# A change to a kernel

A Trainium2 kernel in Tile. Each change is traced through the code before it is run; then its result is given, and at the end why.

## The inputs

From the reference program:

~~~python
D_MODEL = 1024
BATCH = 1
SEQ = 256
DEPTH = 2
N_A = DEPTH // 2
N_B = DEPTH - N_A
MEM_LEN = 256
MEM_HEADS = 4
MEM_HEAD_DIM = D_MODEL // 8
MEM_WIDTH = MEM_HEADS * MEM_HEAD_DIM
CONV_DIM = D_MODEL
CONV_WIDTH = 3
FOX_HEADS = 8
FOX_HEAD_DIM = D_MODEL // FOX_HEADS
FOX_WIDTH = FOX_HEADS * FOX_HEAD_DIM
D_FF = ((8 * D_MODEL // 3 + 255) // 256) * 256
Q_BLOCK = 128
RMS_EPS = 1e-6
NEG_INF = float(np.finfo(np.float32).min)
DEPTH_2 = 1
N_DIFF_HEADS = 4
DIFF_HEAD_DIM = 64
DIFF_WIDTH = N_DIFF_HEADS * 2 * DIFF_HEAD_DIM
N_MLA_HEADS = 4
MLA_NOPE_DIM = 128
MLA_ROPE_DIM = 64
MLA_QK_DIM = MLA_NOPE_DIM + MLA_ROPE_DIM
MLA_V_DIM = 128
MLA_Q_RANK = 384
MLA_KV_RANK = 256
MLA_WIDTH = N_MLA_HEADS * MLA_V_DIM
MIX_WIDTH = DIFF_WIDTH + MLA_WIDTH
IN_WIDTH = 3 * DIFF_WIDTH + MLA_Q_RANK + MLA_KV_RANK + MLA_ROPE_DIM
IN_SPLITS = [DIFF_WIDTH, 2 * DIFF_WIDTH, 3 * DIFF_WIDTH,
             3 * DIFF_WIDTH + MLA_Q_RANK, 3 * DIFF_WIDTH + MLA_Q_RANK + MLA_KV_RANK]
def setup_inputs(seed=0):
    out = dict(first_inputs(seed))
    for name, value in second_inputs(seed + 1).items():
        if name != "x":
            out[name + "_2"] = value
    for name, value in third_inputs(seed + 2).items():
        if name != "x":
            out[name + "_3"] = value
    return out
def setup_inputs(seed=0):
    import zlib
    import numpy as np
    out = dict(_drawn_inputs(seed))
    spreads = {}
    factors = {'mem_norm': 7.947,
     'kv_norm': 4.986,
     'g_q_lat_2': 3.062,
     'rel_bias_3': 2.693,
     'norm_mix_w_3': 5.851,
     'norm_ffn_w_3': 12.444,
     'a_log_3': 3.061,
     'dt_bias_3': 8.0,
     'gdn_norm_w_3': 8.0,
     'q_norm_w_3': 8.0,
     'k_norm_w_3': 8.0,
     'router_b_3': 37.893,
     'b1_3': 23.916,
     'b2_3': 64.0}
    for name, (base, spread) in spreads.items():
        noise = np.random.default_rng([zlib.crc32(name.encode()), seed]).standard_normal(out[name].shape)
        drawn = base * np.exp(spread * noise) if base else spread * noise
        out[name] = __import__('jax').numpy.asarray(drawn.astype(out[name].dtype))
    for name, factor in factors.items():
        out[name] = (out[name] * factor).astype(out[name].dtype)
    return out
~~~

## The kernel

This version passes the check below. Parts that the changes do not touch are left out, as marked.

~~~python
import math
from contextlib import ExitStack, nullcontext
from itertools import chain
import numpy as np
import concourse.bacc as bacc
import concourse.bass as bass
import concourse.tile as tile
from concourse import mybir
from concourse.bass_utils import run_bass_kernel_spmd
F32 = mybir.dt.float32
F32R = mybir.dt.float32r
BF16 = mybir.dt.bfloat16
# ... lines 13 to 15 left out
PSUM = bass.MemoryType.PSUM
# ... lines 17 to 25 left out
BIGS = 4
SMALLS = 64
PARTS = 3
# ... lines 29 to 67 left out
def offsets(table):
    o, at = {}, 0
    for n, w in table:
        o[n] = (at, at + w)
        at += w
    return o, at
# ... lines 74 to 76 left out
def const_table():
# ... lines 78 to 91 left out
    for qb, at, n in ((0, 0, 128), (1, 128, 256)):
        r = qb * 128 + p[:, None] - np.arange(n)[None, :]
        rel[:, at:at + n] = np.where(r >= 0, -r, BIG)
# ... lines 95 to 141 left out
def const_moe():
# ... lines 143 to 153 left out
    put("base", np.where(np.arange(32) < BIGS, 128, SMALLS)[None, :])
# ... lines 155 to 163 left out
CONST2 = {n: CONST.pop(n) for n in ("rel", "cos", "sin", "rot")}
# ... lines 165 to 168 left out
def layouts(i):
# ... lines 170 to 238 left out
    for j, n in enumerate(("lambda_q1", "lambda_k1", "lambda_q2", "lambda_k2")):
# ... lines 240 to 266 left out
class Norm:
    urgent = warm = False
    tag = "aux"
    def __init__(s, net, x, weight=None, eps=D * EPS):
        s.net, s.x, s.weight, s.eps = net, x, weight, eps
    def sums(s, c):
# ... lines 273 to 276 left out
        n.nc.scalar.activation(q, s.x[:, c], AF.Square,
                               scale=1.0 if s.weight is None else s.weight[:, c:c + 1])
# ... lines 279 to 288 left out
class Gained(Norm):
    def __init__(s, net, x, gain, shift=None):
        super().__init__(net, x)
        s.gain, s.shift, s.urgent = gain, shift, shift is not None
        s.parts = [t[:, :, :T if shift is None else T + 2] for t in net.xparts()]
        if shift is not None:
            for i in range(2):
                hi, lo = (t[:, :, T + i] for t in s.parts)
                net.nc.vector.tensor_copy(hi, shift)
                net.nc.vector.tensor_sub(lo, shift, hi.bitcast(F32))
    def step(s, c):
        s.net.gain1(*s.parts, s.x, s.gain, c)
        s.sums(c)
class Modulated(Norm):
# ... lines 303 to 307 left out
    def step(s, c):
        s.sums(c)
        s.net.nc.scalar.activation(s.xa[:, c], s.x[:, c], AF.Copy, scale=s.a[:, c:c + 1])
    def finish(s):
        nc, xa = s.net.nc, s.xa
        for c in range(8):
            nc.vector.tensor_mul(xa[:, c], xa[:, c], s.rstd)
            nc.scalar.activation(xa[:, c], xa[:, c], AF.Identity, bias=s.shift[:, c:c + 1])
            if c % 2 == 0:
                s.net.busy(xa[:, c], "aux", 2)
# ... lines 318 to 332 left out
    def statistics(s, after=None):
# ... lines 334 to 346 left out
class Net:
    def __init__(s, nc, tc, ctx, I, O):
# ... lines 349 to 352 left out
        s.xp = E(tc.tile_pool(name="xp", bufs=1))
        s.hp = E(tc.tile_pool(name="hp", bufs=1))
        s.front = ctx.enter_context(ExitStack())
        s.ps = s.front.enter_context(tc.tile_pool(name="ps", bufs=1, space=PSUM))
# ... lines 357 to 374 left out
    def bank(s, name="mm", shape=(128, 512), tag="mm", bufs=3):
        return s.ps.tile(list(shape), F32, name=name, tag=tag, bufs=bufs)
    def acc(s):
        return [s.ps.tile([128, 2, 256], F32, name=f"acc{i}", tag=f"acc{i}") for i in range(4)]
# ... lines 379 to 400 left out
    def parted(s):
        return [s.hp.tile([128, 2 * UNIT], F32R, name=n, tag=n, bufs=PARTS) for n in ("whi", "wlo")]
    def split(s, hi, lo, x):
        a = s.nc.scalar.activation(hi, x, AF.Copy)
        s.nc.vector.tensor_sub(lo, x, hi.bitcast(F32))
        return a
    def mm3(s, out, w, x, first, last):
        mm = s.nc.tensor.matmul
        mm(out, w[0], x[0], start=first, stop=False, skip_group_check=True)
# ... lines 410 to 413 left out
    def gain1(s, hi, lo, x, g, c):
        h = hi[:, c, :T]
        s.nc.scalar.activation(h, x[:, c], AF.Copy, scale=g[:, c:c + 1])
# ... lines 417 to 423 left out
    def rstd(s, x, n, chunks, scale=1.0, lhs=None, name="rstd", tables=False):
        nc = s.nc
        p = s.bank("ssq", (128, 256), "aux", 1)
        for i, c in enumerate(chunks):
            q = s.sp.tile([128, T], F32, name="sq", tag="sq", bufs=2)
            sq = nc.scalar.activation(q, c, AF.Square)
            nc.tensor.matmul(p, (s.c("ones")[:, :128] if lhs is None else lhs), q, start=i == 0,
# ... lines 431 to 457 left out
    def tables(s, name, after=None):
        load = lambda: s.nc.scalar.preload_act_table_set(name)
        if after is None:
# ... lines 461 to 468 left out
    def ffn(s, nm, w, residual, start=None):
        nc = s.nc
        xg = nm.parts
        acc = s.acc()
        act = {}
        def up(j):
            if nm.shift is None:
                p = s.bank("gu")
                ps = [(p[:, i * T:(i + 1) * T], i == 0) for i in range(2)]
            else:
                ps = [(s.bank("gu", (128, T + 2)), True) for i in range(2)]
            if j == 0 and start is None:
                s.projs([next(w), next(w)], xg, ps)
            else:
                for i in range(2):
                    s.projs([next(w)], xg, ps[i:i + 1])
            if j == 0:
                if start is not None:
                    start()
                s.early = nm.exp
                s.tables(SILU, nm.exp)
            a = s.sp.tile([128, T], F32, name="fa", tag="A")
            (g, _), (u, _) = ps
            b = s.sp.tile([128, T], F32, name="fb", tag="B")
            nc.vector.tensor_mul(a, g[:, :T], nm.rstd)
            if nm.shift is None:
# ... lines 495 to 508 left out
        def down(j):
            d = next(w)
            for c in range(8):
                cs = slice(c * 128, c * 128 + 128)
                s.mm3(acc[c // 2][:, c % 2], (d[0][:, cs], d[1][:, cs]), act[j],
                      j == 0 and c % 2 == 0, j == NF - 1)
        for j in range(NF + 1):
            if j < NF:
                up(j)
            if j:
                down(j - 1)
            next(s.side, None)
        for c in range(8):
            residual(c, acc[c // 2][:, c % 2])
# ... lines 523 to 532 left out
        def f(c, p):
            s.nc.vector.scalar_tensor_tensor(xn[:, c], p, 0.5, x[:, c], op0=ALU.mult, op1=ALU.add)
            then(c)
        return f
    def full_step(s, x, xn, then):
        def f(c, p):
            s.nc.vector.tensor_add(xn[:, c], p, x[:, c])
            then(c)
        return f
    def gated_step(s, x, gate, xn, then):
        def f(c, p):
            s.nc.vector.scalar_tensor_tensor(xn[:, c], p, gate[:, c:c + 1], x[:, c], op0=ALU.mult,
                                             op1=ALU.add)
            then(c)
        return f
    def projs(s, us, xg, ps):
        for k in range(8):
            ks = slice(k * 128, k * 128 + 128)
            for w, (p, first) in zip(us, ps):
                s.mm3(p, (w[0][:, ks], w[1][:, ks]), (xg[0][:, k], xg[1][:, k]), first and k == 0, k == 7)
    def proj(s, w, xg, p, first=True):
        s.projs([w], xg, [(p, first)])
    def out_proj(s, w, ys, residual, then=lambda: None):
        acc = s.acc()
        for j, y in enumerate(ys):
            u = next(w)
            for c in range(8):
                cs = slice(c * 128, c * 128 + 128)
                s.mm3(acc[c // 2][:, c % 2], (u[0][:, cs], u[1][:, cs]), y,
                      j == 0 and c % 2 == 0, j == len(ys) - 1)
        then()
        for c in range(8):
            residual(c, acc[c // 2][:, c % 2])
    def column(s, r, name):
        p = s.bank("colp", (128, 2), "aux", 1)
# ... lines 568 to 573 left out
    def attend(s, h, logits, vs, out, scale=1.0, causal=True, rows=slice(0, 128), deep=2):
        nc = s.nc
        lg = s.bank("lg", (128, 2, 256), f"acc{h % deep}", 1)
# ... lines 577 to 595 left out
        s.weigh(h, e, vs, out, causal, rows, deep)
    def weigh(s, h, e, vs, out, causal=True, rows=slice(0, 128), deep=2):
        nc = s.nc
        pt = s.bank("pt", (128, 2, 256), *((f"acc{2 + h % 2}", 1) if deep == 2 else ()))
        ns = (128, 256) if causal else (256, 256)
        for qb in range(2):
            for kc in range(ns[qb] // 128):
                nc.tensor.transpose(pt[:, kc, qb * 128:(qb + 1) * 128],
                                    e[:, qb, kc * 128:(kc + 1) * 128], s.c("ident"))
        pT = s.sp.tile([128, 2, 256], F32, name="pT", tag="pT", bufs=s.EB)
        lo = 128 if causal else 0
        nc.scalar.activation(pT[:, 0], pt[:, 0], AF.Copy)
        nc.vector.tensor_copy(pT[:, 1, lo:], pt[:, 1, lo:])
        o = s.bank("pv", (128, 256), "aux", 1)
        nc.tensor.matmul(o[rows], vs(0), pT[:, 0], start=True, stop=False, skip_group_check=True)
        nc.tensor.matmul(o[rows, lo:], vs(1), pT[:, 1, lo:], start=False, stop=True,
                         skip_group_check=True)
        out(o[rows])
    def memory_kv(s, mg, mr, mrc, w):
# ... lines 615 to 617 left out
        for h in range(4):
            p = s.bank("mkp", (128, 256))
            s.proj(next(w), mg, p)
            nc.vector.tensor_mul(mk[:, h], p, mr)
        pv = [s.bank(f"mvp{t}") for t in range(2)]
        for g in range(4):
            u = next(w)
# ... lines 625 to 636 left out
    def parts(s, n):
        t = s.ap.tile
        o = []
        for at, m, k in ((0, 8, "mg"), (8, n - 8, "y")):
            if m:
                a, b = (t([128, m, T], F32R, name=k + z, tag=k + z, bufs=1) for z in "hl")
                o += [(a[:, i], b[:, i]) for i in range(m)]
        return o
    def memory_attention(s, w, xg, r, mk, mv, out):
        for h in range(4):
            p = s.bank("qmp", (128, 256))
            s.proj(next(w), xg, p)
# ... lines 649 to 656 left out
    def block1(s, x, following):
# ... lines 658 to 674 left out
        for c in range(8):
            s.gain1(*nm.parts, x, nm.gain, c)
        mem = []
        def memory():
            ms = s.ap.tile([128, 8, T], F32, name="mem", tag="mem", bufs=1)
            for _ in range(WAIT):
# ... lines 681 to 693 left out
        xg, r = nm.parts, nm.rstd
        w = s.stream("wain")
        y = s.parts(12)
        def out(h, p):
            s.split(*y[8 + h], p)
# ... lines 699 to 702 left out
        for c in range(8):
            p = s.bank("up", (128, 256))
            s.proj(next(w), xg, p)
            u = s.sp.tile([128, T], F32, name="u", tag="A")
            nc.vector.tensor_mul(u, p, r2)
            p = s.bank("cp", (128, 256))
            s.proj(next(w), xg, p)
# ... lines 710 to 718 left out
            s.proj(next(w), xg, p)
# ... lines 720 to 738 left out
        s.proj(next(w), kg, p)
        c16 = s.log_sigmoid_cumsum(p, rk)
        kk = s.ap.tile([128, 8, T], F32, name="kk", tag="mem", bufs=1)
        for h in range(8):
            p = s.bank("kp", (128, 256))
            s.proj(next(w), kg, p)
# ... lines 745 to 747 left out
        pv = s.acc()
        for k in range(8):
            u = next(w)
# ... lines 751 to 765 left out
        xg, r = nm.parts, nm.rstd
        w = s.stream("wbq")
        y = s.parts(12)
# ... lines 769 to 772 left out
        for h in range(8):
            p = s.bank("qp", (128, 256))
            s.proj(next(w), xg, p)
# ... lines 776 to 795 left out
    def log1p_exp(s, z, w, tags=("B", "C", "D")):
        nc = s.nc
        e, t, q = (s.sp.tile(list(z.shape), F32, name=n, tag=g) for n, g in
                   zip(("l1e", "l1t", "l1q"), tags))
# ... lines 800 to 811 left out
    def log_sigmoid_cumsum(s, p, r):
        nc = s.nc
        z = s.sp.tile([16, T], F32, name="fz", tag="A")
# ... lines 815 to 829 left out
    def modulation(s, name, bname):
# ... lines 831 to 833 left out
        for n in range(6):
            a = s.xp.tile([128, 1024], F32, name="macc", tag="macc", bufs=1)
            for k in range(8):
# ... lines 837 to 844 left out
                if k == 7:
                    for h in range(2):
                        p = s.bank("modp", (128, 4, 128), "aux", 1)
# ... lines 848 to 864 left out
    def unit(s, w, nm, name):
        p = s.bank(name, (128, T + 2))
        s.proj(next(w), nm.parts, p)
        return p
    def turned(s, w, nm, out, name):
        t = s.sp.tile([128, T], F32, name=name, tag="C")
        s.normed(nm, s.unit(w, nm, name + "p"), t)
        p = s.bank(name + "t", (128, 2, 128), "aux", 1)
        for i in range(2):
            s.nc.tensor.transpose(p[:, i], t[:, i * 128:(i + 1) * 128], s.c("ident"))
        s.nc.scalar.activation(out, p, AF.Copy)
    def latent(s, w, n, nm, gain, name):
        nc = s.nc
        t = s.ap.tile([128, n, T], F32, name=name, tag=name)
        ps = [s.bank("latp", (128, T + 2)) for _ in range(n)]
        s.projs([next(w) for _ in range(n)], nm.parts, [(p, True) for p in ps])
        for c, p in enumerate(ps):
# ... lines 882 to 898 left out
    def block2(s, nm, following):
# ... lines 900 to 919 left out
        p = s.bank("lamp", (128, 2), "aux", 1)
# ... lines 921 to 933 left out
        for c in range(6):
# ... lines 935 to 939 left out
            if c < 4:
                nc.scalar.activation(qn[:, c], p, AF.Copy)
            else:
                t = s.sp.tile([128, T], F32, name="qr", tag="D")
                nc.scalar.activation(t, p, AF.Copy)
                s.rope(qp[:, c - 4], t)
        wk = s.stream("wkvup")
        u = next(wk)
        for h in range(4):
# ... lines 949 to 952 left out
            nc.scalar.activation(kn[:, h], p, AF.Copy)
        u = next(wk)
# ... lines 955 to 964 left out
        y = s.parts(8)
        rel = s.c("rel")
        ns = (128, 256)
        at = (slice(0, 128), slice(128, 384))
        for h in range(4):
# ... lines 970 to 976 left out
            for i in range(2):
                hs = slice(i * 64, i * 64 + 64)
                lg = s.bank("lg", (128, 2, 256), f"acc{i}", 1)
# ... lines 980 to 984 left out
                for qb in range(2):
                    j = 2 * i + qb
                    nc.vector.scalar_tensor_tensor(l[:, at[qb]], rel[:, at[qb]], 2.0 ** (-2.0 * (h + 1)),
                                                   lg[:, qb, :ns[qb]], op0=ALU.mult, op1=ALU.add)
                    nc.vector.tensor_reduce(m[:, j:j + 1], l[:, at[qb]], axis=AX.X, op=ALU.max,
                                            negate=True)
                    nc.scalar.activation(e[:, qb, :ns[qb]], l[:, at[qb]], AF.Exp, bias=m[:, j:j + 1],
# ... lines 992 to 1001 left out
            def out(p, h=h):
                o = s.sp.tile([128, T], F32, name="do", tag="C")
                nc.vector.tensor_copy(o, p)
                r = s.rstd(o, 128, [o], name="dr")
                nc.vector.scalar_tensor_tensor(o, o, gd, r, op0=ALU.mult, op1=ALU.mult)
                s.split(*y[h], o)
            s.weigh(h, es[0], lambda kc, h=h: dv[:, kc, h * 128:(h + 1) * 128], out)
# ... lines 1009 to 1032 left out
    def deltanet(s, w, nm, between):
# ... lines 1034 to 1041 left out
        def bank(name, tag, w=64):
            return s.bank(name, (128, 2, 4, w), tag, 1)
        p = s.unit(w, nm, "sp")
        early = [s.bank("cvp", (128, T + 2)) for _ in range(2)]
        s.projs([next(w) for _ in range(2)], nm.parts, [(a, True) for a in early])
        sr = s.sp.tile([16, T], F32, name="sr", tag="sr", bufs=1)
        s.normed(nm, p, sr, rows=slice(0, 16))
        p = s.bank("spt", (128, 2, 16), "aux", 1)
# ... lines 1050 to 1066 left out
        p = s.bank("gcp", (128, 4, 8), "aux", 1)
        same = s.c("same")
        for j, m in enumerate((s.c("tri"), same, same[:, 0:1].to_broadcast([128, 128]),
# ... lines 1070 to 1095 left out
        def conv(out, c):
            p = early.pop(0) if early else s.unit(w, nm, "cvp")
# ... lines 1098 to 1109 left out
        def sums(x, name):
            p = s.bank(name, (128, 2, 4), "aux", 1)
# ... lines 1112 to 1138 left out
        LT, S, TT, Y = (tile(n, (2, 4, 64)) for n in ("LT", "S", "TT", "Y"))
# ... lines 1140 to 1149 left out
        def diagonal(x, y):
            for i in range(2):
                nc.scalar.activation(x[half[i], :, half[i]], y[half[i]], AF.Copy)
# ... lines 1153 to 1157 left out
        for t in range(2):
            diagonal(SB[:, t], S[:, t])
            nc.scalar.activation(TT[:, t], quad("s1p", f"acc{t}", SB[:, t], lambda h: s.c("id64")),
                                 AF.Copy)
        for b in range(1, 5):
# ... lines 1163 to 1166 left out
            for t in range(2):
                p = quad("yp", f"acc{t}", BB[:, t], lambda h: TT[:, t, h])
                nc.scalar.activation(Y[:, t], p, AF.Copy)
                diagonal(YB[:, t], p)
                p = quad("dtp", f"acc{t}", SB[:, t], lambda h: Y[:, t, h])
                nc.vector.tensor_sub(TT[:, t], TT[:, t], p)
                p = quad("dsp", f"acc{2 + t}", YB[:, t], lambda h: S[:, t, h])
# ... lines 1174 to 1181 left out
        nc.scalar.activation(Y[snd[0], :, :, a], p[snd[0]], AF.Copy)
# ... lines 1183 to 1186 left out
        nc.scalar.activation(S[fst[0], :, :, b], p[fst[0]], AF.Copy, scale=-1.0)
        nc.vector.tensor_scalar(S[fst[1], :, :, b], p[fst[1]], -1.0, None, op0=ALU.mult)
        for t in range(2):
            p = s.bank("ktp", (128, 4, 128), "aux", 1)
            for h in range(4):
                nc.tensor.transpose(p[:, h], ka[:, h, t * 128:(t + 1) * 128], ident)
            for h in range(4):
                nc.scalar.activation(kd[:, t, h], p[:, h], AF.Copy, scale=dk[:, t, h:h + 1])
# ... lines 1195 to 1199 left out
        p = bank("kqp", "aux")
# ... lines 1201 to 1210 left out
        for h in range(4):
            va = s.sp.tile([128, T], F32, name="va", tag="A")
            sl = conv(va, 8 + h)
            p = s.bank("vtp", (128, 2, 128), "aux", 1)
            for t in range(2):
                nc.tensor.transpose(p[:, t], va[:, t * 128:(t + 1) * 128], ident)
            for t in range(2):
                nc.scalar.activation(R[:, t, h], p[:, t], AF.Copy, scale=beta[:, t, h:h + 1])
        s.tables(LN_EXP, sl)
        state = None
        for n in range(4):
# ... lines 1222 to 1224 left out
            if state is not None:
# ... lines 1226 to 1229 left out
                for h in range(4):
                    nc.scalar.activation(e[r, h], p[r, h], AF.Copy, scale=ebr[r, t, h:h + 1])
# ... lines 1232 to 1235 left out
            nc.scalar.activation(u[r, t], p[r], AF.Copy)
            if n < 3:
# ... lines 1238 to 1242 left out
                if state is None:
# ... lines 1244 to 1249 left out
            if state is not None:
# ... lines 1251 to 1253 left out
                for h in range(4):
                    nc.scalar.activation(o[r, t, h], p[r, h], AF.Copy, scale=eg[r, t, h:h + 1])
            p = s.bank("o2p", (128, 4, 128), "aux", 1)
            for h in range(4):
                mm(p[r, h], AT[r, t, h], u[r, t, h], start=True, stop=True)
            if state is None:
                nc.scalar.activation(o[r, t], p[r], AF.Copy)
# ... lines 1261 to 1270 left out
        for t, h in TH:
            nc.scalar.activation(o[:, t, h], o[:, t, h], AF.Copy, scale=f[:, t, h:h + 1])
# ... lines 1273 to 1275 left out
        for h in range(4):
            p = s.bank("otp", (128, 2, 128), f"acc{h}", 1)
# ... lines 1278 to 1285 left out
    def sparse_attention(s, w, nm):
# ... lines 1287 to 1291 left out
        rr = s.sp.tile([8, 512], F32, name="rr", tag="e", bufs=s.EB)
        nc.vector.tensor_copy(rr, p[0:8])
        rd = s.tc.dram_tile([8, 512], F32, name="rd")
        nc.scalar.dma_start(rd, rr)
# ... lines 1296 to 1305 left out
        for c in range(4):
            qi = s.sp.tile([128, T], F32, name="qi", tag="D")
            s.normed(nm, s.unit(w, nm, "qip"), qi)
            for a in range(2):
                h = 2 * c + a
                hs = slice(a * 64, a * 64 + 64)
                lg = s.bank("idx", (128, 2, 256), f"acc{h % 4}", 1)
# ... lines 1313 to 1334 left out
        p = s.bank("qk2", (128, 256), "aux", 1)
# ... lines 1336 to 1372 left out
            def out(p, h=h):
                hs = slice((h % 2) * 64, (h % 2) * 64 + 64)
                s.split(hi[hs, h // 2], lo[hs, h // 2], p)
# ... lines 1376 to 1378 left out
    def mixer3(s, nm):
# ... lines 1380 to 1406 left out
        s.first = []
        def first():
            for k in range(PARTS):
                w, t = s.raw(I["wmoe1"][k]), s.parted()
                s.split(*t, w)
                s.first.append(t)
        s.out_proj(s.stream("wout3"), ya + yb, s.gated_step(x, mod[:, 16:24], xn, step), first)
# ... lines 1414 to 1416 left out
    def moe(s, x, nm, ctx):
# ... lines 1418 to 1421 left out
        s.ps = ctx.enter_context(s.tc.tile_pool(name="pm", bufs=1, space=PSUM))
        s.sp = mp
        aux = lambda n, w: s.bank(n, w, "aux", 2)
# ... lines 1425 to 1432 left out
        lp = aux("lgp", W)
# ... lines 1434 to 1450 left out
        cp = aux("cntp", (128, 64))
# ... lines 1452 to 1457 left out
        tp = aux("selT", (128, 2, 128))
        for t in range(2):
            nc.tensor.transpose(tp[0:32, t], sel[:, t], ident)
        nc.scalar.activation(sT, tp[0:32].rearrange("p a b -> p (a b)"), AF.Copy)
# ... lines 1462 to 1468 left out
        pp = aux("ordp", (128, 3, 32))
# ... lines 1470 to 1481 left out
        for t in range(2):
            for i in range(2):
                p = aux("htp", (128, 4, 128))
# ... lines 1485 to 1496 left out
        p = aux("gatp", (128, 2, 128))
# ... lines 1498 to 1501 left out
        p = aux("gater", W)
        for t in range(2):
            mm(p[:, t], gT[:, t * 128:t * 128 + 128], perm[0:32], start=True, stop=True)
        ghl = mp.tile([128, 2, 32, 2], F32R, name="ghl")
        nc.vector.tensor_copy(ghl[:, :, :, 0], p)
        nc.vector.tensor_sub(ghl[:, :, :, 1], p, ghl[:, :, :, 0].bitcast(F32))
        X, GT, GS, Y, A = {}, {}, {}, {}, {}
        def scatter(r, G):
            p = aux("gtp", (128, 512))
            q, g = p[:, 0:256], p[:, 256:258]
            for t in range(2):
                nc.tensor.transpose(q[:, t * 128:t * 128 + 128], G.bitcast(F32)[:, t], ident)
            for t in range(2):
                mm(g, G[:, t], ghl[:, t, r], start=t == 0, stop=t == 1, skip_group_check=True)
            GT[r] = mp.tile([128, 256], F32R, name="GT", tag="GT", bufs=8)
            GS[r] = mp.tile([128, 1], F32, name="gs", tag="gs", bufs=8)
            def out(r=r):
                nc.scalar.activation(GT[r], q, AF.Copy)
                nc.vector.tensor_reduce(GS[r], g, axis=AX.X, op=ALU.add)
            return out
        def gather(r, n):
            G = mp.tile([128, 2, n, 128], F32R, name="G", tag="G", bufs=1)
            slots, w = ("iota", 128) if n == 2 else ("twice", SMALLS)
            for t in range(2):
                for a in range(n):
                    nc.vector.tensor_scalar(G[:, t, a], k_(slots), pos[:, t, r + a:r + a + 1], None,
                                            op0=ALU.is_equal)
            xg = [mp.tile([128, 8, 2, 128], F32R, name="gx", tag="gx", bufs=3) for _ in range(2)]
            for a in range(n):
                X[r + a] = (xg[a][:, :, 0], xg[a][:, :, 1]) if n == 2 else xg[a // 2][:, :, a % 2]
            def chunk(k):
                p = aux("gp", (128, n, 2, w))
                for i, src in enumerate((hh, hl)):
                    for t in range(2):
                        mm(p[:, :, i], src[:, t, k * 128:(k + 1) * 128], G[:, t, :, 0:w], start=t == 0,
                           stop=t == 1)
                def out():
                    for a in range(2):
                        q = p[:, a] if n == 2 else p[:, 2 * a:2 * a + 2].rearrange("p a b c -> p a (b c)")
                        nc.scalar.activation(xg[a][:, k], q, AF.Copy)
                return out
            return [lambda k=k: chunk(k) for k in range(8)] + [lambda a=a: scatter(r + a, G[:, :, a])
                                                               for a in range(n)]
        big = lambda r: r < BIGS
        expert = {}
        def fetch(what, r, k):
            d, n = (I["wmoe1"], 8) if what == "up" else (I["wmoe2"], 4)
            if r == 0:
                return raw(d[k])
            if r not in expert:
                expert[r] = nc.values_load(order[0:1, r:r + 1], engines=(mybir.EngineType.SP,), min_val=0,
                                           max_val=31)
            return raw(d[bass.ds(expert[r] * n + k, 1)].rearrange("e p c -> (e p) c"))
        def raw(ap):
            s.turn = (s.turn + 1) % (RAWS + 1)
            if s.turn:
                return s.raw(ap)
            w = mp.tile([128, 2 * UNIT], F32, name="rawm", tag="rawm", bufs=1)
# ... lines 1560 to 1568 stand in the diff
            t = s.parted()
            s.split(*t, w)
            return False, t
        def terms(r, x, plain, w):
            if big(r):
                return (x[0], w[0]), (x[0], w[1]), (x[1], w[0])
            return ((x.bitcast(F32), w[0]),) if plain else ((x, w[0]), (x, w[1]))
        steps = {}
        def at(r, slot, *fs):
            steps.setdefault((r + slot // 12, slot % 12), []).extend(fs)
        def run(r, slot):
            for f in steps.pop((r, slot), ()):
                f()
        def pair_of(step, r, slot, behind=2):
            at(r, slot, lambda: at(r, slot + behind, step()))
        P = {}
        def up(r):
            p = P[r] = s.bank("p1", (128, 2048), "up", 1)
            for k in range(8):
                x = tuple(z[:, k] for z in X[r]) if big(r) else X[r][:, k]
                ts = terms(r, x, *parts("up", r, k))
                for j, (xi, wi) in enumerate(ts):
                    for n in range(4):
                        ns = slice(n * 512, n * 512 + 512)
                        mm(p[:, ns], xi, wi[:, ns], start=k == 0 and j == 0, stop=False,
                           skip_group_check=True)
                    if j == 0:
                        run(r, k)
            for n in range(4):
# ... lines 1598 to 1606 stand in the diff
                    k = 2 * u + i
                    xk = tuple(z[:, k] for z in a) if big(q) else a[:, k]
                    ts = terms(q, xk, *t)
                    for j, (xi, wi) in enumerate(ts):
                        for n in range(2):
                            c = i * UNIT + n * 512
                            mm(p[:, n * 512:n * 512 + 512], xi, wi[:, c:c + 512], start=k == 0 and j == 0,
                               stop=k == 7 and j == len(ts) - 1, skip_group_check=True)
                    if i == j == 0:
# ... lines 1616 to 1624 stand in the diff
            b = A[r]
            nc.vector.scalar_tensor_tensor(b[:, 1024:2048], b[:, 1024:2048], 1.0, b[:, 0:1024], op0=ALU.add,
                                           op1=ALU.mult)
        def take(r):
            p = P[r]
# ... lines 1630 to 1636 stand in the diff
        def halves(r):
            h = 64 * (r % 2)
            return slice(h, h + 64), slice(64 - h, 128 - h)
        def fold(r, n):
            if big(r):
                return
            own, _ = halves(r)
            ns = slice(n * 1024, n * 1024 + 1024)
# ... lines 1645 to 1655 stand in the diff
            if big(r):
                hi, lo = A[r] = t[:, :, 0], t[:, :, 1]
            else:
                t5 = t.rearrange("p k a (b c) -> p k a b c", b=2)
                hi, lo = t5[:, :, :, 0], t5[:, :, :, 1]
                p = p.rearrange("p k (a c) -> p k a c", a=2)
                A[r], A[r + 1] = t[:, :, 0], t[:, :, 1]
            def out(n):
                ks = slice(4 * n, 4 * n + 4)
                nc.scalar.activation(hi[:, ks], p[:, ks], AF.Copy, scale=1.0 / ALPHA)
                nc.vector.scalar_tensor_tensor(lo[:, ks], p[:, ks], 1.0 / ALPHA, hi[:, ks].bitcast(F32),
                                               op0=ALU.mult, op1=ALU.subtract)
            return out
        def weigh(r, n):
            if n == 0:
                Y[r] = [mp.tile([128, 1024], F32R, name=a, tag=a, bufs=2) for a in ("yh", "yl")]
            yh, yl = Y[r]
            ns = slice(n * 512, n * 512 + 512)
            nc.scalar.activation(yh[:, ns], P[r][:, ns], AF.Copy, scale=GS[r])
            nc.vector.scalar_tensor_tensor(yl[:, ns], P[r][:, ns], GS[r], yh[:, ns].bitcast(F32),
                                           op0=ALU.mult, op1=ALU.subtract)
        g2 = lambda c: mod[:, 40 + c:41 + c]
        def back(p, c, rs, first=True, last=True):
            cs = slice(c * 128, c * 128 + 128)
            ts = [(Y[r][q][:, cs], GT[r]) for r in rs for q in range(2)]
            for i, (y, g) in enumerate(ts):
                mm(p, y, g, start=first and i == 0, stop=last and i == len(ts) - 1, skip_group_check=True)
        def combine(r, c2):
            p = aux("cbp", (128, 2, 256))
            for c in range(2):
                back(p[:, c], 2 * c2 + c, (r, r + 1))
            o = acc[:, 2 * c2:2 * c2 + 2]
            return lambda: nc.vector.tensor_add(o, o, p)
        for f in gather(0, 2):
            f()()
        b1 = mp.tile([128, 2048], F32R, name="b1")
        b = mp.tile([128, 2048], F32, name="braw", tag="gx", bufs=3)
        nc.scalar.dma_start(b, I["b1"])
        b2 = s.xp.tile([32, 1024], F32, name="b2", tag="macc", bufs=1)
        nc.scalar.dma_start(b2, I["b2"])
        er = mp.tile([128, 32], F32R, name="er")
        nc.vector.tensor_copy(er[0:64, 0:BIGS], perm[0:64, 0:BIGS])
        nc.vector.tensor_scalar(er[0:64, BIGS:], perm[0:64, BIGS:], 0.5, None, op0=ALU.mult)
        nc.vector.tensor_scalar(er[64:128], perm[64:128], 0.0, None, op0=ALU.mult)
        acc = s.xp.tile([128, 8, T], F32, name="acc", tag="xgl", bufs=1)
        def bias1():
            s.tables(SILU, nc.scalar.activation(b1, b, AF.Copy))
            nc.vector.tensor_sub(b1[32:64], b[32:64], b1[32:64].bitcast(F32))
        def bias2(c2):
            p = aux("b2p", (128, 2, 256))
# ... lines 1706 to 1712 stand in the diff
            q = r - 1 if r < BIGS else r - 2
            d = {0: (), 1: (), BIGS: (BIGS - 2,), BIGS + 1: (), BIGS + 2: (BIGS - 1,)}.get(
                r, (r - 2,) if r < BIGS else (r - 3,))
            for z in d:
                at(r, 1, lambda z=z: weigh(z, 0))
                at(r, 2, lambda z=z: weigh(z, 1))
                if z % 2:
                    for c2 in range(4):
                        pair_of(lambda z=z, c2=c2: combine(z - 1, c2), r, 4 + c2, 1)
            t = r - 1 if r <= BIGS else r - 2 if r % 2 == 0 else -1
            if t >= 0:
                at(r, 0, lambda t=t: activate(t))
                at(r, 1, lambda t=t: silu(t))
                at(r, 2, lambda t=t: gated(t))
                def turned(t=t, r=r):
                    out = turn(t)
                    at(r, 6, lambda: out(0))
# ... lines 1730 to 1762 stand in the diff
                elif r == BIGS:
                    half = down(BIGS - 1, r)
                    next(half)
                    next(half)
                    run(r, 10)
                    run(r, 11)
                else:
                    run(r, 8)
                    run(r, 9)
                    for _ in half:
# ... lines 1773 to 1803 stand in the diff
            weigh(31, 1)
            for c in range(8):
                back(ps[c // 2][:, c % 2], c, (31,), False)
                nc.vector.scalar_tensor_tensor(acc[:, c], ps[c // 2][:, c % 2], g2(c), acc[:, c],
# ... lines 1808 to 1813 stand in the diff
        mm = nc.tensor.matmul
        p = s.bank("posp", (128, 2, 32), "aux", 2)
        mm(p[:, 0], before, sel[:, 0], start=True, stop=True)
        mm(p[:, 1], before, sel[:, 1], start=True, stop=False)
        mm(p[:, 1], s.c("ones")[:, :128], sel[:, 0], start=False, stop=True)
        nc.vector.scalar_tensor_tensor(pos, p, 1.0, sel, op0=ALU.add, op1=ALU.mult)
        nc.vector.tensor_scalar(pos, pos, -1.0, None, op0=ALU.add)
    def most(s, mp, sel, base):
        nc = s.nc
        p = s.bank("cnt", (128, 32), "aux", 2)
        for t in range(2):
            nc.tensor.matmul(p, s.c("ones")[:, :128], sel[:, t], start=t == 0, stop=t == 1)
        over = mp.tile([128, 32], F32, name="over")
        nc.vector.tensor_sub(over, p, base)
        top = mp.tile([128, 1], F32, name="top")
        nc.vector.tensor_reduce(top, over, axis=AX.X, op=ALU.max)
        topi = mp.tile([128, 1], mybir.dt.int32, name="topi")
        nc.vector.tensor_scalar(topi, top, 0.0, None, op0=ALU.max)
        return nc.values_load(topi[0:1, 0:1], min_val=0, max_val=T)
    def overflow(s, mp, n, acc, sel, gate, more, iota, before, hh, hl, g2):
        nc = s.nc
        pgd = s.tc.dram_tile([32, 128, 4], F32, name="pgd")
        with s.tc.If(n > 0):
            pos = mp.tile([128, 2, 32], F32, name="poso", tag="ex")
            s.places(pos, sel, before)
            q = s.bank("below", (128, 32), "aux", 2)
            nc.tensor.matmul(q, s.c("ones")[0:32, :128], more[0:32], start=True, stop=True)
            base = mp.tile([128, 32], F32, name="baseo", tag="kr")
            nc.vector.tensor_scalar(base, q, 31.5 - BIGS, 128.0 - SMALLS, op0=ALU.is_gt, op1=ALU.mult)
            nc.vector.tensor_scalar(base, base, float(SMALLS), None, op0=ALU.add)
            pg = mp.tile([128, 32, 4], F32, name="pg", tag="tp", bufs=1)
            for t in range(2):
                nc.vector.tensor_sub(pg[:, :, t], pos[:, t], base)
                nc.vector.tensor_copy(pg[:, :, 2 + t], gate[:, t])
            nc.scalar.dma_start(pgd.rearrange("e p c -> p e c"), pg)
            s.past(mp, pgd, 0.0, acc, iota, hh, hl, g2)
        with s.tc.If(n > 128):
            s.past(mp, pgd, -128.0, acc, iota, hh, hl, g2)
    def past(s, mp, pgd, shift, acc, iota, hh, hl, g2):
        nc, I = s.nc, s.I
        mm = nc.tensor.matmul
        ident, ones = s.c("ident"), s.c("ones")
        aux = lambda n, w: s.bank(n, w, "aux", 2)
        with s.tc.For_i(0, 32) as e:
            c4 = mp.tile([128, 4], F32, name="c4", tag="gs", bufs=8)
            nc.sync.dma_start(c4, pgd[bass.ds(e, 1)].rearrange("e p c -> (e p) c"))
            G = mp.tile([128, 2, 128], F32, name="Go", tag="G", bufs=1)
            for t in range(2):
                nc.vector.tensor_scalar(c4[:, t:t + 1], c4[:, t:t + 1], shift, None, op0=ALU.add)
                nc.vector.tensor_scalar(G[:, t], iota, c4[:, t:t + 1], None, op0=ALU.is_equal)
            GT = mp.tile([128, 256], F32, name="GTo", tag="GT", bufs=8)
            q = aux("gto", (128, 2, 128))
            for t in range(2):
                nc.tensor.transpose(q[:, t], G[:, t], ident)
            nc.vector.tensor_copy(GT, q.rearrange("p a b -> p (a b)"))
            gs = mp.tile([128, 1], F32, name="gso", tag="gs", bufs=8)
            q = aux("gso", (128, 1))
# ... lines 1871 to 1874 left out
            for k in range(8):
                q = aux("xo", (128, 128))
                ks = slice(k * 128, k * 128 + 128)
                for i, (src, t) in enumerate(((hh, 0), (hh, 1), (hl, 0), (hl, 1))):
                    mm(q, src[:, t, ks].bitcast(F32), G[:, t], start=i == 0, stop=i == 3)
                nc.vector.tensor_copy(xg[:, k], q)
            def product(x, w, width, tag, b=None):
                p = s.bank("po", (128, width), tag, 1)
                for u in range(4 * width // UNIT):
                    r = s.raw(w[bass.ds(e * (4 * width // UNIT) + u, 1)].rearrange("e p c -> (e p) c"))
                    for i in range(4):
                        k, m = divmod(2 * u + i // 2, width // UNIT)
                        c = m * UNIT + i % 2 * 512
                        mm(p[:, c:c + 512], x[:, k], r[:, i * 512:i * 512 + 512], start=k == 0,
                           stop=k == 7 and b is None, skip_group_check=True)
                for m in range(width // UNIT if b is not None else 0):
# ... lines 1891 to 1897 left out
            p = product(xg, I["wmoe1"], 2048, "up", I["b1"])
# ... lines 1899 to 1910 left out
            for k in range(8):
                q = aux("bto", (128, 128))
                nc.tensor.transpose(q, b[:, k * 128:(k + 1) * 128], ident)
                nc.vector.tensor_copy(bt[:, k], q)
            p = product(bt, I["wmoe2"], 1024, "p2")
# ... lines 1916 to 1919 left out
            for c in range(8):
                q = aux("yo", (128, 256))
                mm(q, y[:, c * 128:(c + 1) * 128], GT, start=True, stop=True)
                nc.vector.scalar_tensor_tensor(acc[:, c], q, g2(c), acc[:, c], op0=ALU.mult, op1=ALU.add)
        nc.sync.dma_start(s.O["out"], acc)
def build(nc, tc, I, O):
    with ExitStack() as ctx:
# ... lines 1927 to 1931 left out
        for _ in range(8):
# ... lines 1933 to 1969 left out
~~~

## The check

Each version is built for the chip and then run in the instruction-level simulator with its race detector on. The run must end, and the outputs must be finite and agree with the reference within bounds. A version can fail by a data race, a semaphore race, a deadlock, NaN or inf, wrong values, a read of memory that it has not written, or a refusal by the build. The simulator fills memory that was never written with NaN and refuses most reads of bytes that still belong to an earlier tile. Tile gives a tile its slot at its first write; tiles of one tag take their slots in the order in which the code first writes them, while other ready work may be reordered; a deadlock over slots is found when the kernel is built.

## Change 1, to the kernel above

~~~diff
--- before.py
+++ after.py
@@ -1560,9 +1560,10 @@
             nc.sync.dma_start(w, ap)
             return w
         s.turn = 0
+        ready = {("up", 0, k): (False, t) for k, t in enumerate(s.first)}
         def parts(what, r, k):
-            if what == "up" and r == 0 and k < PARTS:
-                return False, s.first[k]
+            if (what, r, k) in ready:
+                return ready.pop((what, r, k))
             w = fetch(what, r, k)
             if not big(r) and k == 1:
                 return True, (w,)
@@ -1598,9 +1599,9 @@
                 ns = slice(n * 512, n * 512 + 512)
                 mm(p[:, ns], er[:, r:r + 1].to_broadcast([128, 128]), b1[:, ns], start=False, stop=True,
                    skip_group_check=True)
-        def down(q, r, tag="p2"):
+        def down(q, r, p=None):
             a = A.pop(q)
-            p = P[q] = s.bank("p2", (128, 1024), tag, 1)
+            p = P[q] = s.bank("p2", (128, 1024), "p2", 1) if p is None else p
             for u in range(4):
                 t = parts("down", q, u)
                 for i in range(2):
@@ -1616,9 +1617,6 @@
                         run(r, 8 + u)
                 run(r, 8 + u)
                 yield
-        def bound(b, g, u):
-            nc.vector.tensor_scalar(b[:, 0:1024], g, 7.0, None, op0=ALU.min)
-            nc.vector.tensor_scalar(b[:, 1024:2048], u, 7.0, -7.0, op0=ALU.min, op1=ALU.max)
         def silu(r):
             nc.scalar.activation(A[r][:, 0:1024], A[r][:, 0:1024], AF.Silu, scale=ALPHA)
         def gated(r):
@@ -1630,7 +1628,9 @@
             if big(r) or r % 2 == 0:
                 A[r] = mp.tile([128, 2048], F32, name="ml", tag="ml", bufs=1)
             if big(r):
-                return bound(A[r], p[:, 0:1024], p[:, 1024:2048])
+                nc.vector.tensor_scalar(A[r][:, 0:1024], p[:, 0:1024], 7.0, None, op0=ALU.min)
+                nc.scalar.activation(A[r][:, 1024:2048], p[:, 1024:2048], AF.Copy)
+                return
             own, other = halves(r)
             for ns in (slice(0, 1024), slice(1024, 2048)):
                 nc.scalar.activation(A[r - r % 2][own, ns], p[other, ns], AF.Copy)
@@ -1645,11 +1645,13 @@
             b = A[r - r % 2][own, ns]
             nc.vector.tensor_add(b, b, P[r][own, ns])
         def activate(r):
+            b = A[r]
             if not big(r):
-                bound(A[r], A[r][:, 0:1024], A[r][:, 1024:2048])
-        def turn(r):
+                nc.vector.tensor_scalar(b[:, 0:1024], b[:, 0:1024], 7.0, None, op0=ALU.min)
+            nc.vector.tensor_scalar(b[:, 1024:2048], b[:, 1024:2048], 7.0, -7.0, op0=ALU.min, op1=ALU.max)
+        def turn(r, p=None):
             b = A[r]
-            p = s.bank("atp", (128, 8, 128), "p2", 1)
+            p = s.bank("atp", (128, 8, 128), "p2", 1) if p is None else p
             t = mp.tile([128, 8, 2, 128], F32R, name="tp", tag="tp", bufs=1)
             for k in range(8):
                 nc.tensor.transpose(p[:, k], b[:, 1024 + k * 128:1152 + k * 128], ident)
@@ -1706,7 +1708,7 @@
             for c in range(2):
                 cs = slice((2 * c2 + c) * 128, (2 * c2 + c) * 128 + 128)
                 mm(p[:, c], b2[:, cs], gT, start=True, stop=True)
-            nc.scalar.activation(acc[:, 2 * c2:2 * c2 + 2], p, AF.Copy)
+            return lambda: nc.scalar.activation(acc[:, 2 * c2:2 * c2 + 2], p, AF.Copy)
         at(0, 3, bias1)
         n_over = s.most(mp, sr, k_("base"))
         for r in range(32):
@@ -1730,33 +1732,32 @@
                     at(r, 7, lambda: out(1))
                 at(r, 3, turned)
             if r != 0:
-                at(r, 9 if r == BIGS else 10, lambda r=r: take(r))
-                at(r, 9 if r == BIGS else 10, lambda r=r: fold(r, 0))
-                at(r, 9 if r == BIGS else 11, lambda r=r: fold(r, 1))
-            if r == 3 or r % 4 == 2 and BIGS < r < 30:
-                g = r + 1 if r == 3 else r + 2
-                spots = [(3, k) for k in range(12)] if r == 3 else (
+                early = r in (BIGS, 31)
+                at(r, 9 if early else 10, lambda r=r: take(r))
+                at(r, 9 if early else 10, lambda r=r: fold(r, 0))
+                at(r, 10 if r == 31 else 9 if early else 11, lambda r=r: fold(r, 1))
+            if r == 2:
+                for c2 in range(4):
+                    pair_of(lambda c2=c2: bias2(c2), r, 3 + c2)
+            if r in (1, 3) or r % 4 == 2 and BIGS < r < 30:
+                g = r + 1 if r < BIGS else r + 2
+                spots = [(r, k) for k in range(12)] if r < BIGS else (
                     [(r, 8 + k) for k in range(4)] + [(r + 1, k) for k in range(8)])
                 def begin(g=g, spots=spots):
-                    for f, (rr, k) in zip(gather(g, 4), spots):
+                    for f, (rr, k) in zip(gather(g, 2 if big(g) else 4), spots):
                         if (rr, k) == spots[0]:
                             at(rr, k + 2, f())
                         else:
                             pair_of(f, rr, k)
                 at(*spots[0], begin)
+        at(31, 10, lambda: activate(30))
         order_ = s.tc.manual_schedule(engines={mybir.EngineType.PE, mybir.EngineType.Activation,
                                                mybir.EngineType.DVE})
         with order_:
             for r in range(32):
                 up(r)
                 if r == 0:
-                    for f in gather(2, 2):
-                        f()()
-                    for c2 in range(4):
-                        bias2(c2)
                     take(0)
-                    for k in range(8, 12):
-                        run(0, k)
                 elif r < BIGS or r > BIGS + 1:
                     for _ in down(r - 1 if r < BIGS else r - 2, r):
                         pass
@@ -1773,31 +1774,35 @@
                         pass
                     run(r, 10)
                     run(r, 11)
-            activate(30)
             silu(30)
-            weigh(29, 0)
-            weigh(29, 1)
             gated(30)
-            out = turn(30)
+            ready["down", 30, 0] = parts("down", 30, 0)
+            u = s.bank("tail", (128, 2048), "up", 1)
+            out = turn(30, u[:, 0:1024].rearrange("p (a b) -> p a b", b=128))
+            d = down(30, 32, u[:, 1024:2048])
+            def left():
+                weigh(29, 0)
+                weigh(29, 1)
+            out(0)
+            out(1)
+            at(32, 8, left)
             for c2 in range(4):
-                combine(28, c2)()
-                if c2 % 2:
-                    out(c2 // 2)
-            for _ in down(30, 32):
+                pair_of(lambda c2=c2: combine(28, c2), 32, 9 + c2 // 2, 1)
+            for _ in d:
                 pass
-            d = down(31, 33, "up")
-            next(d)
-            weigh(30, 0)
-            next(d)
-            weigh(30, 1)
+            d = down(31, 33)
             next(d)
             for c in range(8):
                 nc.vector.scalar_tensor_tensor(acc[:, c], acc[:, c], g2(c), x[:, c], op0=ALU.mult,
                                                op1=ALU.add)
+            next(d)
+            next(d)
+            weigh(30, 0)
+            weigh(30, 1)
             for _ in d:
                 pass
-            p = s.bank("cbl", (128, 4, 256), "p2", 1)
-            ps = [p[:, 0:2], p[:, 2:4], aux("cbl", (128, 2, 256)), aux("cbl", (128, 2, 256))]
+            ps = [u[:, i * 512:i * 512 + 512].rearrange("p (a b) -> p a b", b=256) for i in range(2)] + [
+                aux("cbl", (128, 2, 256)) for _ in range(2)]
             for c in range(8):
                 back(ps[c // 2][:, c % 2], c, (30,), c % 2 == 0, False)
             weigh(31, 0)
@@ -1808,6 +1813,7 @@
                                                op0=ALU.mult, op1=ALU.add)
                 if c % 2:
                     nc.sync.dma_start(s.O["out"][:, c - 1:c + 1], acc[:, c - 1:c + 1])
+        assert not steps
         s.overflow(mp, n_over, acc, sel, gate, more, k_("iota"), k_("before"), hh, hl, g2)
     def places(s, pos, sel, before):
         nc = s.nc
~~~

### Trace

1. The hunks in order:
- `ready` replaces the `s.first` test in `parts`.
- `down` takes an optional PSUM view `p` instead of a tag.
- `bound` goes. In `take`, a big expert clips its gate half on VectorE and copies its up half on ScalarE.
- `activate` clips the up half for every expert, and `turn` takes an optional `p`.
- `bias2` returns its copy as a lambda.
- Step tables: `take`/`fold` of r=31 move to slots 9/9/10, `bias2` goes to r=2 slots 3 to 6, `gather(2, 2)` goes to r=1, and `activate(30)` goes to (31,10).
- r=0 loses its eager gather, its `bias2` calls and its runs of slots 8 to 11.
- Tail: tile `u` (tag "up", 4 banks) holds the transposes, expert 30's down product and the first four combine outputs. `down(31, 33)` returns to "p2".
- `assert not steps` is new.

2. `ready`. Keys ("up",0,0..2) hold `(False, t)`, the tuple shape returned before, and each is popped once by `up(0)`. In the tail, `parts("down", 30, 0)` finds no key, fetches and splits, and the result is stored. `down(30)` at u=0 pops it. For k=0 the `plain` branch does not apply, so `terms` receives the same kind of value. Its whi/wlo slot comes from a tile last read in `down(29, 31)`, which is earlier on PE. This closes.

3. Arithmetic of the clamp. A big `take(r)` writes b[0:1024]=min(g,7) and b[1024:2048]=raw u. The next r, slot 0, runs `activate`, clipping u to ±7. Slot 1 runs `silu` on the gate half, and slot 2 runs `gated`. For a small expert both clips stand in `activate`. Every b byte is written before use. ScalarE and VectorE read P[r] in columns 0:1024 and 1024:2048, banks 0-1 and 2-3, so they do not share a bank, which the Trainium skill's PSUM page requires of two engines that access the same quadrant at the same time. Both outputs are SBUF float32.

4. Does `gather(2, 2)` at r=1 find room? Tag "gx" has 3 buffers: X[0], X[1] and `braw`. `begin` runs at (1,0). X[0]'s readers ended with `up(0)`, and `braw`'s readers are the two instructions of `bias1` at (0,3). Thus X[2] and X[3] have two free slots while X[1] lives. At (3,0), `gather(4, 4)` wants two: those of X[1] and X[2] are free while X[3] lives. It returns 8+2=10 steps: slots 0 to 9, outs at 2 to 11. `down(0, 1)` runs slots 8 to 11, so X[2], GT[2] and GS[2] are complete before `up(2)`.

5. Aux has 2 buffers. At (1,3) chunk 3's matmul is emitted before chunk 1's copy. Can this wait in a circle? Chunk 3 on PE needs the slot of chunk 1, freed by ScalarE. Before that copy ScalarE has the split of up k=3, whose whi slot was freed by k=0's matmuls, already issued on PE, and chunk 0's copy. None of these needs PE beyond chunk 3. No cycle; the middle trips repeat the pattern.

6. `bias2` at r=2: steps at slots 3,4,5,6 and copies at 5,6,7,8. The last copy runs inside `down(1, 2)` at u=0. The first reader of `acc` is `combine(0, 0)`, with step at (3,4) and add at (3,5). The first write precedes the first read. The closure captures the `p` local to each call, and c2 is bound by default.

7. r=0 now runs only slots 0 to 7. Were there steps at (0,8..11)? With r=0, `d` is empty, t=-1, `take` is not registered, and `bias1` sits at slot 3. Nothing is lost. `take(0)` is called directly after `up(0)`, before (1,0) runs `activate(0)`.

8. r=31. `down(29, 31)` drives slots 8 to 11. Slot 9 has `take(31)` then `fold(31, 0)`. Slot 10 has `fold(31, 1)`, and `activate(30)` is appended after it, since that registration follows the loop. `up(31)` finished its bias matmuls before slot 8. Thus all rows of A[30] are summed before clipping.

9. Tail banks. `u` needs the "up" slot; P[31]'s readers, the take and the folds, are already emitted, so it frees. Transposes go to u[:,0:1024], banks 0-1, through a view [128,8,128]. `down(30, 32, u[:, 1024:2048])` fills banks 2-3, with start at k=0, j=0 for each bank. Because `down` is a generator, its `A.pop(30)` happens at the first iteration, after `turn` has set A[30] and after `out(0)`, `out(1)` have written tp. tp's older readers were `down(29, 31)` or earlier. Footprint remains 4+2+2=8 banks.

10. Steps of r=32. Slot 8 runs `left`: `weigh(29)` reads P[29], still in "p2" because nothing has claimed that tag since. Y[29] takes the slot of Y[27], whose combine ran at r=30. Slot 9 runs combine steps 0 and 1. Slot 10 runs steps 2 and 3, then adds 0 and 1. Suspicion: steps 2 and 3 need aux slots whose adds are emitted later. VectorE's earlier instruction there is the split of down u=2; its whi/wlo slot belonged to unit u=2 of expert 29, whose matmuls are earlier on PE. So the adds can run while PE waits, and no cycle arises. Slot 11 runs adds 2 and 3.

11. `down(31, 33)` takes "p2" after `weigh(29)` has been emitted. The acc scaling by g2 comes after all adds. `weigh(30)` reads u banks 2-3 after `down(30)` is complete; Y[30] takes Y[28]'s slot, whose combines are emitted. Then `ps` uses u banks 0-1, whose turn readers were emitted long before, plus two aux tiles free after the adds.

12. Accumulation in `ps`: c=0 starts bank 0 and c=1 comes without start. By the Trainium skill's PSUM page, the start clears the bits of the whole bank, so c=1's columns are overwritten and then accumulated. Expert 31's `back` has first=False and adds. No other start enters those banks between. P[31] is the "p2" tile, read by `weigh(31, ·)`.

13. `assert not steps`. The gather from r=3 ends with an out at slot 13, which is (4,1). Gathers from r=6 to 26 end at (r+1,9). r=4 runs 8 to 11 through two `next` calls and two runs, and r=5 runs 8 to 11 explicitly. r=32 is emptied by `down(30)`, and nothing is registered at 33. The table is empty.

14. The riskiest new access is the shared tile `u`: products in banks 2-3 beside transposes and combine outputs in banks 0-1. It is closed by `out(0)`, `out(1)` standing before every reuse, and by `weigh(30)` reading only columns 1024:2048. The four-deep aux use closes by step 10. No fault was met, so the forecast is that the version passes.

Verdict before the run: it passes the check (chance of passing: 88 in 100).

### Result

The version passed the check. It also gave the right result on a Trainium2 chip.

## Why change 1 passed

A near version read memory that it had not written, or went out of bounds:

~~~text
RuntimeError: Attempt to read data for sbuf tensor tp_28003 (id: 3233) accessed memory that's potentially conflicting with
  - tp_27649 (line 1654, 
~~~

From that version to this one:

~~~diff
--- before.py
+++ after.py
@@ -1561,7 +1561,8 @@
             return w
         s.turn = 0
+        ready = {("up", 0, k): (False, t) for k, t in enumerate(s.first)}
         def parts(what, r, k):
-            if what == "up" and r == 0 and k < PARTS:
-                return False, s.first[k]
+            if (what, r, k) in ready:
+                return ready.pop((what, r, k))
             w = fetch(what, r, k)
             if not big(r) and k == 1:
@@ -1735,5 +1736,5 @@
                 at(r, 9 if early else 10, lambda r=r: take(r))
                 at(r, 9 if early else 10, lambda r=r: fold(r, 0))
-                at(r, 9 if early else 11, lambda r=r: fold(r, 1))
+                at(r, 10 if r == 31 else 9 if early else 11, lambda r=r: fold(r, 1))
             if r == 2:
                 for c2 in range(4):
@@ -1776,4 +1777,5 @@
             silu(30)
             gated(30)
+            ready["down", 30, 0] = parts("down", 30, 0)
             u = s.bank("tail", (128, 2048), "up", 1)
             out = turn(30, u[:, 0:1024].rearrange("p (a b) -> p a b", b=128))
@@ -1782,7 +1784,9 @@
                 weigh(29, 0)
                 weigh(29, 1)
-            at(32, 8, lambda: (out(0), out(1), left()))
+            out(0)
+            out(1)
+            at(32, 8, left)
             for c2 in range(4):
-                pair_of(lambda c2=c2: combine(28, c2), 32, 10 + c2 // 2, 1)
+                pair_of(lambda c2=c2: combine(28, c2), 32, 9 + c2 // 2, 1)
             for _ in d:
                 pass
@@ -1810,4 +1814,5 @@
                 if c % 2:
                     nc.sync.dma_start(s.O["out"][:, c - 1:c + 1], acc[:, c - 1:c + 1])
+        assert not steps
         s.overflow(mp, n_over, acc, sel, gate, more, k_("iota"), k_("before"), hh, hl, g2)
     def places(s, pos, sel, before):
~~~

Expert 30's transposed activations are the easiest thing to break. `turn(30, ...)` creates a new `tp` tile (`bufs=1`), but only `out(0)` and `out(1)` write its eight chunks. `down(30, 32, ...)` is a generator. On its first advance it issues the k=0 matmuls, which read `xk` from `a`, and the printed `run(r, 8 + u)` comes only after them.

The near version queued `at(32, 8, lambda: (out(0), out(1), left()))`. The k=0 product therefore read the new tile before either copy had written it, while those bytes still belonged to the previous `tp`. Its message names exactly such a pair, the new `tp_28003` against the earlier `tp_27649`. That this read is the k=0 one is likely, since the message does not print the reading instruction.

The passing version calls `out(0)` and `out(1)` outside the step table, before `for _ in d:`, and leaves only `left` at slot 8. Expert 30's product then reads written chunks. The rule comes from the check and the message: most reads of bytes that still belong to an earlier tile are refused under a new one.

The early fetch into `ready`, the combine one slot earlier and `fold(31, 1)` one slot later (10 instead of 9) are not named by the message. `assert not steps` only checks that no step is left over.

This version also gave the right result on the chip; the near version there is not run.

The trace in hindsight. The forecast was right. Step 9 decided it: `out(0)`, `out(1)` "have written tp" before the generator's first iteration, which is the order the near version lacked. Step 14 then named the shared tile `u` as the riskiest access, although the near fault lay in `tp`.

Step 4 is false where it says of `gather(4, 4)` "It returns 8+2=10 steps: slots 0 to 9, outs at 2 to 11". That call returns 8+4=12 steps, with outs at 2 to 13, as step 13 uses; 10 belongs to `gather(2, 2)`. Step 3, read in order, swaps the engines: in `take` VectorE reads columns 0:1024 and ScalarE reads 1024:2048. Its conclusion that they share no bank stands.

The result settles the doubts of steps 5 and 10: the aux matmuls emitted before the freeing copies or adds neither deadlock nor race in this build.

To carry over. When a copy that fills a new tile is moved into a step table run from inside a generator, check whether the generator reads that tile before it runs the slot.
